# A change to a kernel

A Trainium2 kernel in raw Bass. Each change is traced through the code before it is run; then its result is given, and at the end why.

## The inputs

From the reference program:

~~~python
D_MODEL = 1024
BATCH = 1
SEQ = 256
DEPTH = 2
N_MIXERS = 2
N_ATTN_LAYERS = (DEPTH + 1) // 2
N_GDN_LAYERS = DEPTH // 2
D_FF = 2816
NORM_EPS = 1e-6
ATTN_Q_HEADS = 16
ATTN_KV_HEADS = 4
ATTN_HEAD_DIM = 64
ATTN_GROUP = ATTN_Q_HEADS // ATTN_KV_HEADS
WINDOW = 128
ATTN_BLOCK = 128
ROPE_DIM = ATTN_HEAD_DIM // 4
ROPE_THETA = 500000.0
ATTN_Q_W = ATTN_Q_HEADS * ATTN_HEAD_DIM
ATTN_KV_W = ATTN_KV_HEADS * ATTN_HEAD_DIM
ATTN_IN = ATTN_Q_W + 2 * ATTN_KV_W
GDN_HEADS = 8
GDN_DK = 128
GDN_DV = 128
GDN_CONV = 4
GDN_CHUNK = 64
GDN_QK_W = GDN_HEADS * GDN_DK
GDN_V_W = GDN_HEADS * GDN_DV
GDN_CONV_W = 2 * GDN_QK_W + GDN_V_W
GDN_IN = GDN_CONV_W + GDN_V_W + 2 * GDN_HEADS
kernel_name = "hybrid_swa_sink_gdn_macaron"
_drawn_inputs = setup_inputs
def setup_inputs(seed: int = 0) -> dict:
    key = jax.random.key(seed)
    ks = jax.random.split(key, 24)
    f32 = jnp.float32
    def nrm(k, shape, fan_in):
        return jax.random.normal(k, shape, f32) * (fan_in ** -0.5)
    def gain(k, shape):
        return 1.0 + 0.05 * jax.random.normal(k, shape, f32)
    x = jax.random.normal(ks[0], (BATCH, SEQ, D_MODEL), f32)
    positions = (jnp.arange(SEQ, dtype=jnp.int32)[None, :]
                 + jax.random.randint(ks[1], (BATCH, 1), 0, 4096, dtype=jnp.int32))
    dt = jnp.exp(jax.random.uniform(ks[17], (N_GDN_LAYERS, GDN_HEADS), f32, np.log(1e-3), np.log(1e-1)))
    return {
        "x": x,
        "positions": positions,
        "ffn1_norm": gain(ks[2], (DEPTH, D_MODEL)),
        "ffn1_w_gate_up": nrm(ks[3], (DEPTH, D_MODEL, 2 * D_FF), D_MODEL),
        "ffn1_w_down": nrm(ks[4], (DEPTH, D_FF, D_MODEL), D_FF),
        "mix_norm": gain(ks[5], (DEPTH, D_MODEL)),
        "ffn2_norm": gain(ks[6], (DEPTH, D_MODEL)),
        "ffn2_w_gate_up": nrm(ks[7], (DEPTH, D_MODEL, 2 * D_FF), D_MODEL),
        "ffn2_w_down": nrm(ks[8], (DEPTH, D_FF, D_MODEL), D_FF),
        "attn_w_in": nrm(ks[9], (N_ATTN_LAYERS, D_MODEL, ATTN_IN), D_MODEL),
        "attn_b_in": 0.02 * jax.random.normal(ks[10], (N_ATTN_LAYERS, ATTN_IN), f32),
        "attn_sinks": jax.random.normal(ks[11], (N_ATTN_LAYERS, ATTN_Q_HEADS), f32),
        "attn_w_out": nrm(ks[12], (N_ATTN_LAYERS, ATTN_Q_W, D_MODEL), ATTN_Q_W),
        "attn_b_out": 0.02 * jax.random.normal(ks[13], (N_ATTN_LAYERS, D_MODEL), f32),
        "gdn_w_in": nrm(ks[14], (N_GDN_LAYERS, D_MODEL, GDN_IN), D_MODEL),
        "gdn_conv_w": nrm(ks[15], (N_GDN_LAYERS, GDN_CONV, GDN_CONV_W), GDN_CONV),
        "gdn_A_log": jnp.log(jax.random.uniform(ks[16], (N_GDN_LAYERS, GDN_HEADS), f32, 1.0, 16.0)),
        "gdn_dt_bias": dt + jnp.log(-jnp.expm1(-dt)),
        "gdn_norm_w": gain(ks[18], (N_GDN_LAYERS, GDN_DV)),
        "gdn_w_out": nrm(ks[19], (N_GDN_LAYERS, GDN_V_W, D_MODEL), GDN_V_W),
        "final_norm": gain(ks[20], (D_MODEL,)),
    }
def setup_inputs(seed=0):
    import zlib
    import numpy as np
    out = dict(_drawn_inputs(seed))
    spreads = {}
    factors = {'gdn_norm_w': 2.681}
    for name, (base, spread) in spreads.items():
        noise = np.random.default_rng([zlib.crc32(name.encode()), seed]).standard_normal(out[name].shape)
        drawn = base * np.exp(spread * noise) if base else spread * noise
        out[name] = __import__('jax').numpy.asarray(drawn.astype(out[name].dtype))
    for name, factor in factors.items():
        out[name] = (out[name] * factor).astype(out[name].dtype)
    return out
~~~

## The kernel

This version passes the check below. Parts that the changes do not touch are left out, as marked.

~~~python
from contextlib import ExitStack
import numpy as np
import concourse.bass as bass
from concourse import mybir
ALU = mybir.AluOpType
ACT = mybir.ActivationFunctionType
F32 = mybir.dt.float32
F32R = mybir.dt.float32r
BF16 = mybir.dt.bfloat16
I32 = mybir.dt.int32
AX = mybir.AxisListType.X
P = 128
D = 1024
SEQ = 256
TT = SEQ // P
KT = D // P
DFF = 2816
FC = 256
NCH = DFF // FC
EPS = 1e-6
BANK = 512
# ... lines 22 to 39 left out
U_FFN = [0] * 4
U_FFN[0] = 0
U_ATT = U_FFN[0] + FFN_UNITS
U_ATT_OUT = U_ATT + ATT_IN_UNITS
U_FFN[1] = U_ATT_OUT + OUT_UNITS
U_FFN[2] = U_FFN[1] + FFN_UNITS
U_GDN = U_FFN[2] + FFN_UNITS
U_GDN_OUT = U_GDN + GDN_IN_UNITS
U_FFN[3] = U_GDN_OUT + OUT_UNITS
# ... lines 49 to 54 stand in the diff
GATE_6, GATE_G, GATE_SUMS = 5, 9, 11
NORM_ROWS, CONV_ROWS = 2 * 3 * KT, CONV * 3 * D // P
def norm_col(e, kt):
    return (e % 3) * 2 * KT + (e // 3) * KT + kt
# ... lines 59 to 62 left out
RSTD_FFN, RSTD_ATT, RSTD_GDN, RSTD_FINAL = [1, 3, 4, 6], 2, 5, 6
# ... lines 64 to 111 left out
def build(nc, x, positions, ffn1_norm, ffn1_w_gate_up, ffn1_w_down, mix_norm, ffn2_norm,
# ... lines 113 to 116 left out
    with ctx:
# ... lines 118 to 123 left out
        xT = sb("xT", [P, KT, 2, SEQ], F32R)
        xT_hi, xT_lo = xT[:, :, 0, :], xT[:, :, 1, :]
# ... lines 126 to 129 left out
        ident = sb("ident", [P, P])
        rstd_rows = sb("rstd_rows", [P, TT, P])
# ... lines 132 to 137 left out
        rstd = sb("rstd", [P, TT])
# ... lines 139 to 141 left out
        with ExitStack() as ffn_mem:
            hT_hi = sb("hT_hi", [P, DFF // P * SEQ], F32R, ffn_mem)
            hT_lo = sb("hT_lo", [P, DFF // P * SEQ], F32R, ffn_mem)
            silu_g = [sb(f"silu_g{i}", [P, TT, FC], F32, ffn_mem) for i in range(2)]
            h_row = [sb(f"h_row{i}", [P, TT, FC], F32, ffn_mem) for i in range(2)]
# ... lines 147 to 177 left out
        with ExitStack() as gdn_mem:
# ... lines 179 to 195 left out
            with ExitStack() as early:
                wba_hi = sb("wba_hi", [P, KT, P], F32R, early)
                wba_lo = sb("wba_lo", [P, KT, P], F32R, early)
                ba_T = sb("ba_T", [P, SEQ], F32, early)
                wba = sb("wba", [P, KT, 2 * GH], F32, early)
# ... lines 201 to 204 left out
                X = [sb(f"X{t}", [P, HG, P], F32, late) for t in range(TT)]
                XT = [sb(f"XT{t}", [P, HG, P], F32, late) for t in range(TT)]
            AT = [y_sb[:, t, D // 2:D].rearrange("p (h n) -> p h n", h=HG) for t in range(TT)]
# ... lines 208 to 230 stand in the diff
        first_split = sem("first_split")
        part_hi = sem("part_hi")
        part_split = sem("part_split")
        hi_ready = sem("hi_ready")
        split_ready = sem("split_ready")
        unit_done = sem("unit_done")
# ... lines 237 to 244 left out
        rows_psum = sem("rows_psum")
        rows_ready = sem("rows_ready")
        early_hi = sem("early_hi")
        early_lo = sem("early_lo")
        xT_psum = sem("xT_psum")
        xT_hi_ready = sem("xT_hi_ready")
        xT_lo_ready = sem("xT_lo_ready")
        ssq_ready = sem("ssq_ready")
        inv_ready = sem("inv_ready")
        rstd_ready = sem("rstd_ready")
# ... lines 255 to 257 left out
        silu_ready = sem("silu_ready")
        h_ready = sem("h_ready")
        b_copied = sem("b_copied")
        g_summed = sem("g_summed")
        g_scaled = sem("g_scaled")
        u_summed = sem("u_summed")
        g_silu = sem("g_silu")
        h_cols = sem("h_cols")
        hT_psum = sem("hT_psum")
        hT_hi_ready = sem("hT_hi_ready")
        hT_lo_ready = sem("hT_lo_ready")
# ... lines 269 to 350 left out
        O_ssq = sem("O_ssq")
        O_final = sem("O_final")
        final_loaded = sem("final_loaded")
# ... lines 354 to 362 stand in the diff
        def block_columns(ap, b, odd):
            return ap.rearrange("p (n h b) -> p n h b", h=2, b=b)[:, :, odd, :]
        def even_odd(ap, odd):
# ... lines 366 to 380 left out
        def looped(i):
            return not isinstance(i, int)
# ... lines 383 to 386 left out
        def _(sp):
            def load(u0, i, src):
                if u0 >= RING or looped(i):
                    wait_split(sp, u0 - RING, i)
                for half in range(2):
                    dst, s = src(half)
                    sp.dma_start(dst(w_raw[u0 % RING]), s).then_inc(raw_loaded[u0 % RING], 16)
# ... lines 394 to 409 left out
            def ffn(f, w_gu, w_down):
                u = U_FFN[f]
                if f:
                    for kh in range(2):
                        gate_up(u + kh, 0, w_gu, kh, 0)
                def two_chunks(i):
                    for c in range(2):
# ... lines 417 to 423 stand in the diff
                at = slice(half * BANK, (half + 1) * BANK)
                sp.dma_start(x_sb[:, t, at], x[0, t * P:(t + 1) * P, at]).then_inc(x_loaded[t][half], 16)
            def load_R(g):
                if g:
                    sp.wait_ge(g_fill, FILLS_G * (g - 1) + FILL_O + TT)
                else:
                    sp.wait_ge(cum_stored, 16)
                for t in range(TT):
                    r = cum_dram[t * GH + HG * g:t * GH + HG * (g + 1), :].rearrange("(o h) n -> o (h n)", o=1)
                    sp.dma_start(Lm[t][:].rearrange("p h n -> p (h n)"),
                                 r.broadcast_to([P, HG * P])).then_inc(R_loaded[t], 16)
# ... lines 435 to 465 left out
            for t in range(TT):
                for half in range(2):
                    at = slice(half * BANK, (half + 1) * BANK)
                    if (t, half) != (1, 0):
                        sp.wait_ge(y_ready[t][half], 1)
                        sp.dma_start(out[0, t * P:(t + 1) * P, at], y_sb[:, t, at]).then_inc(out_stored, 16)
            sp.wait_ge(out_stored, 16 * 2 * TT)
        @block.gpsimd
        def _(pool):
# ... lines 475 to 482 left out
            pool.wait_ge(unit_done, U_ATT)
# ... lines 484 to 508 left out
            pool.wait_ge(unit_done, U_GDN)
# ... lines 510 to 576 left out
            pool.wait_ge(rstd_ready, RSTD_FINAL + 1)
# ... lines 578 to 581 left out
        def _(act):
            def split_hi(u0, i=0):
                act.wait_ge(raw_loaded[u0 % RING], raw_wait(u0, i))
                if u0 >= RING:
                    act.wait_ge(unit_done, u0 - RING + 1 + 4 * i)
                act.activation(w_hi[u0 % RING][:], w_raw[u0 % RING][:], ACT.Copy).then_inc(hi_ready, 1)
            def parts_hi(u0):
                for j in range(4):
                    act.wait_ge(part_loaded[u0][j], 16)
                    at = slice(j * BANK, (j + 1) * BANK)
                    act.activation(w_hi[u0][:, at], w_raw[u0][:, at], ACT.Copy).then_inc(
                        part_hi if j < 3 else hi_ready, 1)
            def piece_hi_part(n, j):
                u0 = U_ATT + n
                act.wait_ge(raw_loaded[u0 % RING], raw_wait(u0, 0))
                act.wait_ge(unit_done, u0 - RING + 1)
                at = slice(j * BANK, (j + 1) * BANK)
                act.activation(w_hi[u0 % RING][:, at], w_raw[u0 % RING][:, at], ACT.Copy).then_inc(
# ... lines 600 to 602 left out
            def root(n, cols=slice(0, TT)):
                act.wait_ge(inv_ready, n)
                act.activation(rstd[:, cols], inv_ms[:, cols], ACT.Sqrt).then_inc(rstd_ready, 1)
            def enter_hi(e, ns=range(4)):
                for n in ns:
                    t, half = quarters(e)[n]
                    act.wait_ge(xT_psum, 4 * e + n + 1)
                    for j in range(4):
                        kt = 4 * half + j
                        z = act.activation(xT_hi[:, kt, t * P:(t + 1) * P], enter_bank(e, n, j), ACT.Copy,
# ... lines 613 to 638 stand in the diff
                        z = act.activation(to[:, m, :], banks[2 * k + m][:, SEQ:2 * SEQ], ACT.Copy)
                    z.then_inc(b_copied, 1)
                split_hi(u + 4, i)
                act.wait_ge(g_scaled, n + 2 * i)
                act.activation(silu_g[j % 2][:], silu_g[j % 2][:], ACT.Silu).then_inc(g_silu, 1)
                split_hi(u + 5, i)
                act.wait_ge(h_cols, n + 2 * i)
                act.activation(hT_hi[:, bass.ds((j + 2 * i) * BANK, BANK)],
                               h_row[j % 2][:].rearrange("p m n -> p (m n)"), ACT.Copy).then_inc(hT_hi_ready, 1)
            def ffn(f):
# ... lines 649 to 658 left out
                split_hi(u + RING - 1)
                if f == 3:
                    act.wait_ge(unit_done, U_FFN[3])
# ... lines 662 to 678 stand in the diff
                    if f == 0 and d == 0:
                        act.dma_start(pos_i[:], positions.rearrange("o (t p) -> p (o t)", p=P),
                                      allow_slow_non_contiguous=True).then_inc(pos_loaded, 16)
# ... lines 682 to 685 left out
            for n, w in enumerate([ffn1_norm, mix_norm, ffn2_norm]):
                act.dma_start(norm_rows[n * 2 * KT:(n + 1) * 2 * KT, :],
# ... lines 688 to 691 left out
            act.activation(norm_cols[:], bank[7][:, 0:NORM_ROWS], ACT.Copy).then_inc(cols_ready, 1)
            act.wait_ge(cols_ready, 1)
            act.wait_ge(xT_psum, 1)
            for j in range(4):
# ... lines 696 to 700 left out
                act.activation(w_hi[0][:, at], w_raw[0][:, at], ACT.Copy).then_inc(first_hi if j < 3 else hi_ready, 1)
            ffn(0)
            enter_hi(E_ATT)
            act.wait_ge(unit_done, U_ATT)
            act.dma_start(b_in[:], attn_b_in[0:1, :].broadcast_to([P, 3 * BANK])).then_inc(a_loaded, 16)
            act.dma_start(b_out[:], attn_b_out[0:1, :].broadcast_to([P, D])).then_inc(a_loaded, 16)
            act.dma_start(sink[:], attn_sinks[0:1, :].broadcast_to([P, HQ])).then_inc(a_loaded, 16)
# ... lines 708 to 712 left out
            def att_evac(f, dst, src):
                act.wait_ge(a_fill, f + 1)
                act.activation(dst, src, ACT.Copy).then_inc(a_evac, 1)
# ... lines 716 to 726 left out
            for s in range(STEPS + 3):
                for n, (c, t) in enumerate(OUTS):
                    if s == HI_STEP[n]:
                        act.wait_ge(oT_psum, n + 1)
                        act.activation(a_oT_hi[:, 4 * c:4 * c + 4, t * P:(t + 1) * P],
                                       bank[2 * c + t][:].rearrange("p (k n) -> p k n", k=4),
                                       ACT.Copy).then_inc(o_hi_ready, 1)
# ... lines 734 to 765 left out
            enter_hi(E_GDN)
            for t in range(TT):
                square(E_GDN, t, x_sb[:, t, :], y_sb[:, t, :])
            act.wait_ge(unit_done, U_GDN)
            act.dma_start(wba[:], gdn_w_in[0].rearrange("(t p) n -> p t n", p=P)[:, :, 4 * D:4 * D + 2 * GH]
                          ).then_inc(g_loaded, 16)
            act.dma_start(head_vec[:, 0, :], gdn_A_log[0:1, :].broadcast_to([P, GH])).then_inc(g_loaded, 16)
            act.dma_start(head_vec[:, 1, :], gdn_dt_bias[0:1, :].broadcast_to([P, GH])).then_inc(g_loaded, 16)
# ... lines 774 to 782 stand in the diff
            def conv_products(g, part):
                n = 4 * g + part
                if g and part == 0:
                    split_hi(U_GDN + 2 * n + 4)
# ... lines 787 to 797 left out
            def split_hi_part(u0, j):
                act.wait_ge(raw_loaded[u0 % RING], raw_wait(u0, 0))
                act.wait_ge(unit_done, u0 - RING + 1)
# ... lines 801 to 804 left out
            def conv_silu(g, part):
                act.wait_ge(conv_sum, HG * (3 * g + part + 1))
                act.activation(cT[part][:], cT[part][:], ACT.Silu).then_inc(conv_ready, 1)
# ... lines 808 to 814 left out
            def g_copy(g, f, dst):
                act.wait_ge(g_fill, FILLS_G * g + f + 1)
                act.activation(dst, bank[4 + f % 2][:].rearrange("p (h n) -> p h n", h=HG),
                               ACT.Copy).then_inc(g_evac_act, 1)
            def copy(ready, value, dst, b, signal):
                act.wait_ge(ready, value)
                act.activation(dst, bank[b][:].rearrange("p (h n) -> p h n", h=HG), ACT.Copy).then_inc(signal, 1)
            for g in range(NG):
                def b_and_a():
                    act.wait_ge(ba_psum, 1)
                    act.activation(ba_T[:], bank[6][:, 0:SEQ], ACT.Copy).then_inc(ba_ready, 1)
# ... lines 826 to 841 left out
                if g == 0:
# ... lines 843 to 849 left out
                    act.activation(cum_T[:], bank[3][0:TT * GH, 0:P], ACT.Copy).then_inc(cum_ready, 1)
# ... lines 851 to 871 left out
                def z_gate(t):
                    if g:
                        act.wait_ge(O_final, TT * g)
                    act.activation(y_sb[:, t, 0:HG * DK].rearrange("p (h n) -> p h n", h=HG), bank[t][:].rearrange("p (h n) -> p h n", h=HG),
                                   ACT.Silu, scale=rstd[:, t:t + 1]).then_inc(z_silu, 1)
# ... lines 877 to 887 left out
                for n in range(1, nl):
                    for t in range(TT):
                        act.wait_ge(XT_psum, TT * ((nl - 1) * g + n - 1) + t + 1)
                        act.activation(XT[t][:, 0:2, :], bank[XT_BANK[t]][:, 0:2 * P].rearrange("p (h n) -> p h n", h=2),
                                       ACT.Copy).then_inc(XT_copied, 1)
# ... lines 893 to 916 left out
                for t in range(TT):
                    act.wait_ge(g_fill, FILLS_G * g + FILL_O + t + 1)
                    act.activation(g_oT_hi[:, HG * g:HG * (g + 1), t * P:(t + 1) * P],
                                   bank[4 + t][:].rearrange("p (h n) -> p h n", h=HG),
                                   ACT.Copy).then_inc(o_hi_ready, 1)
# ... lines 922 to 929 left out
            def final_scale(t, half):
                at = slice(half * BANK, (half + 1) * BANK)
                act.wait_ge(rstd_ready, RSTD_FINAL + t + 1)
                act.wait_ge(xw_ready, 2 * t + half + 1)
                act.activation(y_sb[:, t, at], y_sb[:, t, at], ACT.Copy,
                               scale=rstd[:, t:t + 1]).then_inc(y_ready[t][half], 1)
# ... lines 936 to 946 left out
        def _(dve):
# ... lines 948 to 952 left out
            def split_lo(u0, i=0):
                dve.wait_ge(hi_ready, u0 + 1 + 4 * i)
                dve.tensor_tensor(w_lo[u0 % RING][:], w_raw[u0 % RING][:], w_hi[u0 % RING][:].bitcast(F32),
                                  ALU.subtract).then_inc(split_ready, 1)
            def parts_lo(u0):
                for j in range(4):
# ... lines 959 to 963 left out
                    dve.tensor_tensor(w_lo[u0][:, at], w_raw[u0][:, at], w_hi[u0][:, at].bitcast(F32),
                                      ALU.subtract).then_inc(part_split if j < 3 else split_ready, 1)
            def piece_lo_part(n, j):
                u0 = U_ATT + n
                at = slice(j * BANK, (j + 1) * BANK)
# ... lines 969 to 972 left out
                z = dve.tensor_tensor(w_lo[u0 % RING][:, at], w_raw[u0 % RING][:, at],
                                      w_hi[u0 % RING][:, at].bitcast(F32), ALU.subtract)
                if j == 3:
# ... lines 976 to 982 stand in the diff
                    dve.wait_ge(acc_done, 3 * (e - 1) + n + 1)
                else:
                    dve.wait_ge(unit_done, RESIDUAL_UNIT[e - 1])
                dve.scalar_tensor_tensor(x_sb[:, t, half * BANK:(half + 1) * BANK], bank[acc[t][half]][:],
                                         factor, x_sb[:, t, half * BANK:(half + 1) * BANK],
# ... lines 988 to 995 stand in the diff
                    kt = 4 * half + j
                    z = dve.scalar_tensor_tensor(
                        xT_lo[:, kt, t * P:(t + 1) * P], enter_bank(e, n, j),
                        norm_cols[:, norm_col(e, kt):norm_col(e, kt) + 1],
# ... lines 1000 to 1026 stand in the diff
                    z = dve.tensor_tensor(g[:, m, :], banks[m][:, 0:SEQ], g[:, m, :], ALU.add)
                z.then_inc(g_summed, 1)
                dve.wait_ge(g_summed, n + 2 * i)
                dve.tensor_tensor(g[:], g[:], rstd_rows[:].rearrange("p t n -> p (t n)").unsqueeze(1).broadcast_to(
                    [P, 2, SEQ]), ALU.mult).then_inc(g_scaled, 1)
                dve.wait_ge(b_copied, 2 * n + 4 * i)
                for m in range(2):
                    z = dve.tensor_tensor(h[:, m, :], banks[2 + m][:, 0:SEQ], h[:, m, :], ALU.add)
                z.then_inc(u_summed, 1)
                split_lo(u + 4, i)
                dve.wait_ge(u_summed, n + 2 * i)
                dve.wait_ge(g_silu, n + 2 * i)
                dve.scalar_tensor_tensor(h[:], h[:], 0.5, g[:], ALU.mult, ALU.mult).then_inc(h_cols, 1)
                split_lo(u + 5, i)
                dve.wait_ge(hT_hi_ready, NCH * f + j + 1 + 2 * i)
                at = bass.ds((j + 2 * i) * BANK, BANK)
# ... lines 1043 to 1049 stand in the diff
                    enter_lo(e, 0, range(2, 4))
                    enter_lo(e, 1, range(2))
                    residual(e, 2, factor)
                    enter_lo(e, 1, range(2, 4))
                    residual(e, 3, factor)
                    enter_lo(e, 2)
                    enter_lo(e, 3)
                    split_lo(PHASE_UNIT[e] + 2)
                elif e:
                    for n in range(3):
                        residual(e, n, factor)
                    enter_lo(e, 0)
                    enter_lo(e, 1)
                    residual(e, 3, factor)
                    enter_lo(e, 2)
                    enter_lo(e, 3)
                    split_lo(PHASE_UNIT[e] + 2)
                else:
                    enter_lo(e, 1)
                    enter_lo(e, 2)
                    parts_lo(1)
                    enter_lo(e, 3)
                    parts_lo(2)
                inverse_rms(TT * (e + 1))
            def ffn(f, factor):
                u = U_FFN[f]
# ... lines 1076 to 1088 stand in the diff
                    if f == 0 and d == 3:
                        angles()
            def angles():
                dve.wait_ge(pos_loaded, 16)
# ... lines 1093 to 1109 left out
            for j in range(4):
# ... lines 1111 to 1120 left out
                else:
                    z.then_inc(xT_lo_ready, 1)
                    dve.wait_ge(hi_ready, 1)
                dve.tensor_tensor(w_lo[0][:, at], w_raw[0][:, at], w_hi[0][:, at].bitcast(F32),
                                  ALU.subtract).then_inc(first_split if j < 3 else split_ready, 1)
# ... lines 1126 to 1131 left out
            dve.wait_ge(unit_done, U_ATT + 2)
            dve.wait_ge(a_zero, 1)
            dve.wait_ge(rstd_ready, RSTD_ATT)
# ... lines 1135 to 1157 left out
            def q_bias(c, tiles=range(TT)):
                if c and tiles == (0,):
                    dve.wait_ge(q_tile, 1)
                else:
                    dve.wait_ge(unit_done, U_ATT + 4 + 2 * c)
# ... lines 1163 to 1435 left out
            dve.wait_ge(rstd_ready, RSTD_FINAL + 2)
# ... lines 1437 to 1440 left out
        def _(pe):
            def products(out_ap, a, b, start, stop, **kw):
                pe.matmul(out_ap, a[0], b[0], start=start, stop=False, **kw)
                pe.matmul(out_ap, a[0], b[1], start=False, stop=False, **kw)
                return pe.matmul(out_ap, a[1], b[0], start=False, stop=stop, **kw)
# ... lines 1446 to 1448 left out
            def ring(u0, at):
                return w_hi[u0 % RING][:, at], w_lo[u0 % RING][:, at]
            def enter(e, n):
                t, half = quarters(e)[n]
                if e == 0:
                    pe.wait_ge(x_loaded[t][half], 16)
                else:
                    pe.wait_ge(resid_ready, 4 * (e - 1) + n + 1)
                for j in range(4):
                    kt = 4 * half + j
                    z = pe.transpose(enter_bank(e, n, j), x_sb[:, t, kt * P:(kt + 1) * P], ident[:])
                z.then_inc(xT_psum, 1)
            def in_unit(u0, i, kh, banks, e=None):
                by_parts = u0 < FIRST and not looped(i)
                if not by_parts:
                    wait_split(pe, u0, i)
                for t in range(TT):
                    if e is not None and (e or kh or t):
                        pe.wait_ge(xT_lo_ready, 4 * e + quarters(e).index((t, kh)) + 1)
                    for j in range(4):
                        if by_parts and t == 0:
                            if j < 3 and u0 == 0:
                                pe.wait_ge(first_split, j + 1)
                            elif j < 3:
                                pe.wait_ge(part_split, 3 * (u0 - 1) + j + 1)
                            else:
                                wait_split(pe, u0)
                        z = products(bank[banks[t]][:], x_of(4 * kh + j, t), ring(u0, slice(j * BANK, (j + 1) * BANK)),
                                     start=(kh == 0 and j == 0), stop=(kh == 1 and j == 3))
                        if e == 0 and kh == 0 and t == 0 and j != 1:
                            enter(e, max(j, 1))
                    if t == TT - 1:
                        z.then_inc(unit_done, 1)
# ... lines 1482 to 1492 stand in the diff
                    if not by_parts:
                        wait_split(pe, u0, i)
                    for q in range(4):
                        if by_parts and q < 3:
# ... lines 1497 to 1519 stand in the diff
                                         h_row[0][:, t, k * P:(k + 1) * P], ident[:])
                z.then_inc(hT_psum, 1)
            def out_unit(u0, d, n, operand, ready, e, acc=ACC, halfway=None, skip=False):
                wait_split(pe, u0 + d)
                for m, (t, half) in enumerate(quarters(e)):
# ... lines 1525 to 1527 left out
                    for j in range(2):
                        kt = 2 * d + j
# ... lines 1530 to 1532 left out
                        if d == n - 1 and m == 2 and j == 0 and e != 6:
                            enter(e, 0)
                    if m == 3:
                        z.then_inc(unit_done, 1)
                    elif d == n - 1:
                        z.then_inc(acc_done, 1)
                        if m == 2 and e != 6:
                            enter(e, 1)
            def hT(kt, t):
# ... lines 1542 to 1561 stand in the diff
            pe.wait_ge(ident_ready, 1)
            warm(14)
            pe.wait_ge(rows_loaded, 16 * 3)
            pe.transpose(bank[7][:, 0:NORM_ROWS], norm_rows, ident[0:NORM_ROWS, 0:NORM_ROWS]).then_inc(cols_psum, 1)
            enter(0, 0)
# ... lines 1567 to 1577 left out
            def q_part(ms):
                for m in ms:
# ... lines 1580 to 1587 left out
                    elif m > 7 and j == 3:
                        z.then_inc(unit_done, 1)
# ... lines 1590 to 1669 left out
            for d in range(2):
                for j in range(2):
                    z = out_part(1, 0, d, j)
                z.then_inc(unit_done, 1)
                if d == 0:
                    o_transposes_att(len(OUTS) - 1)
            for d in range(2, OUT_UNITS):
                out_unit(U_ATT_OUT, d, OUT_UNITS, att_o,
                         lambda kt, t: pe.wait_ge(o_lo_ready, 2 * (kt // HALF_PAIRS) + t + 1), E_FFN[1], ATT_ACC)
# ... lines 1679 to 1696 left out
            def channel_unit(u0, kh, banks, e=None, part=range(4 * HG)):
                wait_split(pe, u0)
                if e is not None:
                    pe.wait_ge(xT_lo_ready, 4 * e + quarters(e).index((TT - 1, kh)) + 1)
                for m in part:
                    h, j = m // 4, m % 4
                    kt = 4 * kh + j
                    z = products(bank[banks[h // 2]][:, (h % 2) * SEQ:(h % 2 + 1) * SEQ],
                                 ring(u0, slice(j * BANK + h * P, j * BANK + (h + 1) * P)),
                                 (xT_hi[:, kt, :], xT_lo[:, kt, :]),
                                 start=(kt == 0 and h % 2 == 0), stop=(kt == KT - 1),
# ... lines 1708 to 1727 stand in the diff
                        z = products(bank[banks[h // 2]][:, (h % 2) * SEQ:(h % 2 + 1) * SEQ],
                                     ring(u0, slice(j * BANK + h * P, j * BANK + (h + 1) * P)),
                                     (xT_hi[:, kt, :], xT_lo[:, kt, :]),
                                     start=(kt == 0 and h % 2 == 0), stop=(kt == KT - 1), skip_group_check=True)
                    if j == 3:
                        z.then_inc(unit_done, 1)
                    elif kh == 0 and j < 2:
                        enter(E_GDN, 2 + j)
            def by_quarters(u0, banks, part):
                for m in part:
# ... lines 1738 to 1742 left out
                    if m == 4 * HG - 1:
                        z.then_inc(unit_done, 1)
# ... lines 1745 to 1747 left out
            def out_piece(m):
# ... lines 1749 to 1756 left out
                products(bank[ACC[1][half]][:, piece * (BANK // 2):(piece + 1) * (BANK // 2)], gdn_o(j, 1),
                         ring(U_GDN_OUT, slice(at, at + BANK // 2)), start=(j == 0 and piece == 0), stop=False,
                         skip_group_check=True)
# ... lines 1760 to 1936 left out
~~~

## The check

Each version is built for the chip and then run in the instruction-level simulator with its race detector on. The run must end, and the outputs must be finite and agree with the reference within bounds. A version can fail by a data race, a semaphore race, a deadlock, NaN or inf, wrong values, a read of memory that it has not written, or a refusal by the build. The simulator fills memory that was never written with NaN and refuses most reads of bytes that still belong to an earlier tile. The race detector takes semaphore waits and drains, with what follows from them, as order. Queue order serves between TensorE's matmuls and transposes, except in the row-tile case below; on another engine it does not order a compute instruction's write after an earlier compute instruction's read, whatever the distance. It also counts as data races, when nothing orders them, two engines on one PSUM bank and 32-partition quadrant, reads included; two matmuls from different row tiles of one tiling mode into one bank and quadrant; and two Pool instructions in which different Q7 cores both read or both write the same 16 partitions, the cores being counted from each operand's start partition. A wait on an engine's compute instruction covers its earlier compute instructions. Most reads of SBUF or PSUM bytes last written under another tensor's name are refused, padding included.

## Change 1, to the kernel above

~~~diff
--- before.py
+++ after.py
@@ -49,6 +49,7 @@
 U_END = U_FFN[3] + FFN_UNITS
 E_FFN, E_ATT, E_GDN = [0, 2, 3, 5], 1, 4
 ROWS_FFN, ROWS_GDN = [1, 2, 3, 5], 4
+BY_HALVES = {2: 0, 3: 1, 4: 2, 5: 3}
 GDN_COLS = [part * D + g * HG * DK for g in range(NG) for part in range(4)]
 ATT_COLS = [D, 0, BANK]
 A_LOADS, G_LOADS = 3, 4
@@ -208,23 +209,25 @@
             X_of = [[X[t], Lm[t]] for t in range(TT)]
         bank = [ctx.enter_context(nc.psum_tensor(f"bank{i}", [P, BANK], F32)) for i in range(8)]
         FIRST_BANKS = [4, 0, 1, 3]
-        ENTER_BANKS = {0: (4, 6), 1: (4, 2), 2: (4, 2), 3: (4, 6), 5: (4, 2)}
-        FIRST_CHUNK = [(2, 3), (6, 7), (2, 3), (6, 7)]
-        CHUNKS = [[(6, 7, 0, 1), (2, 3, 4, 5)], [(0, 1, 2, 3), (4, 5, 6, 7)],
-                  [(6, 7, 0, 1), (2, 3, 4, 5)], [(0, 1, 2, 3), (4, 5, 6, 7)]]
+        ENTER_BANKS = {0: (4, 6), 1: (4, 2)}
+        FIRST_CHUNK = (2, 3)
+        CHUNKS = [(2, 3, 4, 5), (6, 7, 0, 1)]
         ACC = [(6, 7), (0, 1)]
         ATT_ACC = [(6, 0), (7, 1)]
-        FFN_ACC = [(2, 0), (3, 1)]
-        ACC_OF = [None, ACC, ATT_ACC, FFN_ACC, ACC, ACC, FFN_ACC]
+        ROWS_BANK = 6
+        def acc_of(e):
+            return ATT_ACC if e == E_FFN[1] else ACC
         def enter_bank(e, n, j):
             t, half = quarters(e)[n]
             if e == E_GDN:
                 return bank[((4, 5), (6, 0), (4, 4), (5, 5))[n][j // 2]][:, j * P:(j + 1) * P]
             if e == 0 and n == 0:
                 return bank[FIRST_BANKS[j]][:, 0:P]
+            if e in E_FFN[1:]:
+                return bank[acc_of(e)[t][half]][:, j * P:(j + 1) * P]
             return bank[ENTER_BANKS[e][t] + half][:, j * P:(j + 1) * P]
-        def chunk_banks(f, j):
-            return [bank[b] for b in CHUNKS[f][0 if j % 2 else 1]]
+        def chunk_banks(j):
+            return [bank[b] for b in CHUNKS[j % 2]]
         raw_loaded = [sem(f"raw_loaded{i}") for i in range(RING)]
         part_loaded = [[sem(f"part_loaded{u}_{j}") for j in range(4)] for u in range(FIRST)]
         first_hi = sem("first_hi")
@@ -354,9 +357,10 @@
         xw_ready = sem("xw_ready")
         y_ready = [[sem(f"y_ready{t}_{half}") for half in range(2)] for t in range(TT)]
         out_stored = sem("out_stored")
-        def rounds(eng, body):
-            body(0)
-            with eng.Fori(1, (NCH - 1) // 2) as i:
+        def rounds(eng, f, body):
+            if f == 0:
+                body(0)
+            with eng.Fori(1 if f == 0 else 0, (NCH - 1) // 2) as i:
                 body(i)
         def wait_split(eng, u0, i=0):
             eng.wait_ge(split_ready, u0 + 1 + 4 * i)
@@ -417,7 +421,7 @@
                         for kh in range(2):
                             if u + 2 + 2 * c + kh >= FIRST or looped(i):
                                 gate_up(u + 2 + 2 * c + kh, i, w_gu, kh, 2 * i + 1 + c)
-                rounds(sp, two_chunks)
+                rounds(sp, f, two_chunks)
                 for d in range(DOWN_UNITS):
                     rows(u + GU_UNITS + d, w_down, d)
             def load_x(t, half):
@@ -613,26 +617,29 @@
                                            scale=norm_cols[:, norm_col(e, kt):norm_col(e, kt) + 1])
                         if j == 3:
                             z.then_inc(xT_hi_ready, 1)
-                        elif e == E_GDN and n < 2 and j == 1:
+                        elif e in BY_HALVES and n < 2 and j == 1:
                             z.then_inc(early_hi, 1)
-            def first_chunk(f):
-                u = U_FFN[f]
-                act.wait_ge(unit_done, u + 2)
-                for t in range(TT):
-                    act.activation(silu_g[0][:, t, :], bank[FIRST_CHUNK[f][t]][:, 0:FC], ACT.Silu,
+            def first_chunk():
+                act.wait_ge(unit_done, 2)
+                for t in range(TT):
+                    act.activation(silu_g[0][:, t, :], bank[FIRST_CHUNK[t]][:, 0:FC], ACT.Silu,
                                    scale=rstd[:, t:t + 1]).then_inc(silu_ready, 1)
-                split_hi(u + 4)
-                split_hi(u + 5)
-            def first_hT_hi(f):
-                act.wait_ge(rows_psum, ROWS_FFN[f])
-                act.activation(rstd_rows[:], bank[FIRST_CHUNK[f][0]][:, 0:TT * P].rearrange("p (t n) -> p t n", t=TT),
+                split_hi(4)
+                split_hi(5)
+            def copy_rows(n, b):
+                act.wait_ge(rows_psum, n)
+                act.activation(rstd_rows[:], bank[b][:, 0:TT * P].rearrange("p (t n) -> p t n", t=TT),
                                ACT.Copy).then_inc(rows_ready, 1)
-                act.wait_ge(hT_psum, f + 1)
+            def first_hT_hi():
+                copy_rows(ROWS_FFN[0], FIRST_CHUNK[0])
+                act.wait_ge(hT_psum, 1)
                 act.activation(hT_hi[:, 0:BANK], bank[4][:], ACT.Copy).then_inc(hT_hi_ready, 1)
             def gate_chunk(f, j, i):
-                u, n, banks = U_FFN[f] + 2 * j, (NCH - 1) * f + j, chunk_banks(f, j)
+                u, n, banks = U_FFN[f] + 2 * j, NCH * f + j, chunk_banks(j)
                 act.wait_ge(unit_done, u + 2 + 4 * i)
-                if f or j > 1 or looped(i):
+                if j == 0:
+                    act.wait_ge(hT_lo_ready, NCH * f)
+                elif f or j > 1 or looped(i):
                     act.wait_ge(hT_lo_ready, NCH * f + j - 1 + 2 * i)
                 for k, to in enumerate((silu_g[j % 2], h_row[j % 2])):
                     for m in range(2):
@@ -662,17 +669,20 @@
                     act.dma_start(final_w[:], final_norm.rearrange("(o n) -> o n", o=1).broadcast_to([P, D])
                                   ).then_inc(final_loaded, 16)
                 root(RSTD_FFN[f])
-                act.wait_ge(rstd_ready, RSTD_FFN[f])
-                first_chunk(f)
-                if f == 0:
+                if f:
+                    copy_rows(ROWS_FFN[f], ROWS_BANK)
+                    gate_chunk(f, 0, 0)
+                else:
+                    act.wait_ge(rstd_ready, RSTD_FFN[0])
+                    first_chunk()
                     act.wait_ge(cols_psum, 2)
                     act.activation(conv_cols[:], bank[5][:, 0:CONV_ROWS], ACT.Copy).then_inc(conv_cols_ready, 1)
                 def two_chunks(i):
                     if not looped(i):
-                        first_hT_hi(f)
+                        first_hT_hi()
                     gate_chunk(f, 1, i)
                     gate_chunk(f, 2, i)
-                rounds(act, two_chunks)
+                rounds(act, f, two_chunks)
                 for d in range(DOWN_UNITS - 1):
                     if u + GU_UNITS + d + RING < U_END:
                         split_hi(u + GU_UNITS + d + RING)
@@ -774,9 +784,7 @@
             act.dma_start(norm_w[:], gdn_norm_w[0:1, :].broadcast_to([P, DK])).then_inc(g_loaded, 16)
             split_hi(U_GDN + RING - 1)
             root(RSTD_GDN)
-            act.wait_ge(rows_psum, ROWS_GDN)
-            act.activation(rstd_rows[:], bank[7][:, 0:TT * P].rearrange("p (t n) -> p t n", t=TT),
-                           ACT.Copy).then_inc(rows_ready, 1)
+            copy_rows(ROWS_GDN, 7)
             act.wait_ge(wba_zero, 1)
             act.wait_ge(g_loaded, 16 * G_LOADS)
             act.activation(wba_hi[:, :, 0:2 * GH], wba[:], ACT.Copy).then_inc(wba_hi_ready, 1)
@@ -976,7 +984,7 @@
                     z.then_inc(split_ready, 1)
             def residual(e, n, factor):
                 t, half = quarters(e)[n]
-                acc = ACC_OF[e]
+                acc = acc_of(e)
                 if e - 1 in E_FFN:
                     factor = rstd[:, t:t + 1]
                 if n < 3:
@@ -988,8 +996,8 @@
                                          ALU.mult, ALU.add).then_inc(resid_ready, 1)
             def enter_lo(e, n, js=range(4)):
                 t, half = quarters(e)[n]
-                if e == E_GDN and js[-1] < 2:
-                    dve.wait_ge(early_hi, n + 1)
+                if e in BY_HALVES and js[-1] < 2:
+                    dve.wait_ge(early_hi, 2 * BY_HALVES[e] + n + 1)
                 else:
                     dve.wait_ge(xT_hi_ready, 4 * e + n + 1)
                 for j in js:
@@ -1000,27 +1008,26 @@
                         xT_hi[:, kt, t * P:(t + 1) * P].bitcast(F32), ALU.mult, ALU.subtract)
                     if j == 3:
                         z.then_inc(xT_lo_ready, 1)
-                    elif e == E_GDN and n % 2:
+                    elif e in BY_HALVES and n % 2:
                         z.then_inc(early_lo, 1)
             def inverse_rms(count, cols=slice(0, TT)):
                 dve.wait_ge(ssq_ready, count)
                 after(dve.tensor_scalar(mean_sq[:, cols], ssq[:, cols], 1.0 / D, EPS, ALU.mult, ALU.add))
                 dve.reciprocal(inv_ms[:, cols], mean_sq[:, cols]).then_inc(inv_ready, 1)
-            def first_chunk(f):
-                u = U_FFN[f]
-                for t in range(TT):
-                    dve.wait_ge(silu_ready, TT * f + t + 1)
-                    dve.scalar_tensor_tensor(h_row[0][:, t, :], bank[FIRST_CHUNK[f][t]][:, FC:2 * FC], 0.5,
+            def first_chunk():
+                for t in range(TT):
+                    dve.wait_ge(silu_ready, t + 1)
+                    dve.scalar_tensor_tensor(h_row[0][:, t, :], bank[FIRST_CHUNK[t]][:, FC:2 * FC], 0.5,
                                              silu_g[0][:, t, :], ALU.mult, ALU.mult).then_inc(h_ready, 1)
-                split_lo(u + 4)
-                split_lo(u + 5)
-            def first_hT_lo(f):
-                dve.wait_ge(hT_hi_ready, NCH * f + 1)
+                split_lo(4)
+                split_lo(5)
+            def first_hT_lo():
+                dve.wait_ge(hT_hi_ready, 1)
                 dve.tensor_tensor(hT_lo[:, 0:BANK], bank[4][:], hT_hi[:, 0:BANK].bitcast(F32),
                                   ALU.subtract).then_inc(hT_lo_ready, 1)
-                dve.wait_ge(rows_ready, ROWS_FFN[f])
+                dve.wait_ge(rows_ready, ROWS_FFN[0])
             def gate_chunk(f, j, i):
-                u, n, banks = U_FFN[f] + 2 * j, (NCH - 1) * f + j, chunk_banks(f, j)
+                u, n, banks = U_FFN[f] + 2 * j, NCH * f + j, chunk_banks(j)
                 g, h = silu_g[j % 2], h_row[j % 2]
                 dve.wait_ge(b_copied, 2 * n - 1 + 4 * i)
                 for m in range(2):
@@ -1043,7 +1050,7 @@
                 dve.tensor_tensor(hT_lo[:, at], h[:].rearrange("p m n -> p (m n)"), hT_hi[:, at].bitcast(F32),
                                   ALU.subtract).then_inc(hT_lo_ready, 1)
             def enter(e, factor):
-                if e == E_GDN:
+                if e in BY_HALVES:
                     for n in range(2):
                         residual(e, n, factor)
                     enter_lo(e, 0, range(2))
@@ -1076,13 +1083,17 @@
                 enter(E_FFN[f], factor)
                 split_lo(u + RING - 1)
                 dve.wait_ge(rstd_ready, RSTD_FFN[f])
-                first_chunk(f)
+                if f:
+                    dve.wait_ge(rows_ready, ROWS_FFN[f])
+                    gate_chunk(f, 0, 0)
+                else:
+                    first_chunk()
                 def two_chunks(i):
                     if not looped(i):
-                        first_hT_lo(f)
+                        first_hT_lo()
                     gate_chunk(f, 1, i)
                     gate_chunk(f, 2, i)
-                rounds(dve, two_chunks)
+                rounds(dve, f, two_chunks)
                 for d in range(DOWN_UNITS - 2):
                     if u + GU_UNITS + d + RING < U_END:
                         split_lo(u + GU_UNITS + d + RING)
@@ -1482,11 +1493,11 @@
                     if e and kh == 0:
                         enter(e, 2 + t)
             def gate_chunk(f, j, i):
-                u, n, banks = U_FFN[f] + 2 * j, (NCH - 1) * f + j, chunk_banks(f, j)
+                u, n, banks = U_FFN[f] + 2 * j, NCH * f + j, chunk_banks(j)
                 if looped(i):
                     pe.wait_ge(h_cols, n - 2 + 2 * i)
                 elif j == 2:
-                    pe.wait_ge(hT_lo_ready, NCH * f + 1)
+                    pe.wait_ge(hT_lo_ready, 1)
                 for kh in range(2):
                     u0 = u + kh
                     by_parts = u0 < FIRST and not looped(i)
@@ -1497,23 +1508,43 @@
                             pe.wait_ge(part_split, 3 * (u0 - 1) + q + 1)
                         elif by_parts:
                             wait_split(pe, u0)
-                        kt = 4 * kh + q
-                        for m in range(4):
-                            w = ring(u0, slice(q * BANK + m * P, q * BANK + (m + 1) * P))
-                            pe.matmul(banks[m][:], w[0], xT[:, kt, :, :].rearrange("p s n -> p (s n)"),
-                                      start=(kt == 0), stop=False, skip_group_check=True)
-                            z = pe.matmul(banks[m][:, SEQ:2 * SEQ], w[1], xT_hi[:, kt, :], start=False,
-                                          stop=(kt == KT - 1), skip_group_check=True)
+                        z = channel_step(u0, 4 * kh + q, banks)
                     z.then_inc(unit_done, 1)
                     if j == 1 and kh == 0 and not looped(i):
-                        first_transposes(f)
-            def first_transposes(f):
-                pe.wait_ge(rstd_ready, RSTD_FFN[f])
-                pe.wait_ge(h_ready, TT * (f + 1))
-                for t in range(TT):
-                    z = pe.transpose(bank[FIRST_CHUNK[f][0]][:, t * P:(t + 1) * P], rstd[:, t:t + 1].broadcast_to([P, P]),
-                                     ident[:])
+                        first_transposes()
+            def channel_step(u0, kt, banks):
+                for m in range(4):
+                    w = ring(u0, slice(kt % 4 * BANK + m * P, kt % 4 * BANK + (m + 1) * P))
+                    pe.matmul(banks[m][:], w[0], xT[:, kt, :, :].rearrange("p s n -> p (s n)"),
+                              start=(kt == 0), stop=False, skip_group_check=True)
+                    z = pe.matmul(banks[m][:, SEQ:2 * SEQ], w[1], xT_hi[:, kt, :], start=False,
+                                  stop=(kt == KT - 1), skip_group_check=True)
+                return z
+            def transposed_rstd(n, b):
+                pe.wait_ge(rstd_ready, n)
+                for t in range(TT):
+                    z = pe.transpose(bank[b][:, t * P:(t + 1) * P], rstd[:, t:t + 1].broadcast_to([P, P]), ident[:])
                 z.then_inc(rows_psum, 1)
+            def entered_chunk(f):
+                e, u = E_FFN[f], U_FFN[f]
+                for kh in range(2):
+                    wait_split(pe, u + kh)
+                    for q in range(4):
+                        if kh and q == 3:
+                            transposed_rstd(RSTD_FFN[f], ROWS_BANK)
+                        if q < 3:
+                            pe.wait_ge(early_lo, 6 * BY_HALVES[e] + 3 * kh + q + 1)
+                        else:
+                            pe.wait_ge(xT_lo_ready, 4 * e + 2 * kh + 2)
+                        z = channel_step(u + kh, 4 * kh + q, chunk_banks(0))
+                        if q == 3:
+                            z.then_inc(unit_done, 1)
+                        elif kh == 0 and q < 2:
+                            enter(e, 2 + q)
+                pe.wait_ge(rows_ready, ROWS_FFN[f])
+            def first_transposes():
+                pe.wait_ge(h_ready, TT)
+                transposed_rstd(RSTD_FFN[0], FIRST_CHUNK[0])
                 for k in range(2):
                     for t in range(TT):
                         z = pe.transpose(bank[4][:, k * SEQ + t * P:k * SEQ + (t + 1) * P],
@@ -1542,20 +1573,22 @@
                 at = slice(kt * SEQ + t * P, kt * SEQ + (t + 1) * P)
                 return hT_hi[:, at], hT_lo[:, at]
             def ffn(f, e_next):
-                for kh in range(2):
-                    in_unit(U_FFN[f] + kh, 0, kh, FIRST_CHUNK[f], E_FFN[f])
-                if f == 0:
+                if f:
+                    entered_chunk(f)
+                else:
+                    for kh in range(2):
+                        in_unit(kh, 0, kh, FIRST_CHUNK, E_FFN[0])
                     pe.wait_ge(conv_loaded, 16)
                     pe.transpose(bank[5][:, 0:CONV_ROWS], conv_rows,
                                  ident[0:CONV_ROWS, 0:CONV_ROWS]).then_inc(cols_psum, 1)
                 def two_chunks(i):
                     gate_chunk(f, 1, i)
                     gate_chunk(f, 2, i)
-                rounds(pe, two_chunks)
-                pe.wait_ge(h_cols, (NCH - 1) * (f + 1) - 1)
+                rounds(pe, f, two_chunks)
+                pe.wait_ge(h_cols, NCH * f + NCH - 2)
                 for d in range(DOWN_UNITS):
                     out_unit(U_FFN[f] + GU_UNITS, d, DOWN_UNITS, hT,
-                             lambda kt, t: pe.wait_ge(hT_lo_ready, NCH * f + kt // 2 + 1), e_next, ACC_OF[e_next])
+                             lambda kt, t: pe.wait_ge(hT_lo_ready, NCH * f + kt // 2 + 1), e_next)
             def warm(count):
                 for n in range(count):
                     pe.transpose(bank[5][:, 0:P], ident[:], ident[:])
@@ -1708,20 +1741,14 @@
                                  skip_group_check=True)
                     if m == 4 * HG - 1:
                         z.then_inc(unit_done, 1)
-            def rstd_in_rows():
-                pe.wait_ge(rstd_ready, RSTD_GDN)
-                for t in range(TT):
-                    z = pe.matmul(bank[7][:, t * P:(t + 1) * P], rstd[:, t:t + 1].broadcast_to([P, P]), ident[:],
-                                  start=True, stop=True)
-                z.then_inc(rows_psum, 1)
             def entered_channel_unit(u0, kh, banks):
                 wait_split(pe, u0)
                 for j in range(4):
                     kt = 4 * kh + j
                     if kh and j == 3:
-                        rstd_in_rows()
+                        transposed_rstd(RSTD_GDN, 7)
                     if j < 3:
-                        pe.wait_ge(early_lo, 3 * kh + j + 1)
+                        pe.wait_ge(early_lo, 6 * BY_HALVES[E_GDN] + 3 * kh + j + 1)
                     else:
                         pe.wait_ge(xT_lo_ready, 4 * E_GDN + 2 * kh + 2)
                     for h in range(HG):
~~~

### Trace

1. The hunks in order.
- `BY_HALVES` maps phases 2, 3, 4, 5 to slots 0..3 of `early_hi` and `early_lo`.
- Banks: `CHUNKS` is (2,3,4,5) for even j and (6,7,0,1) for odd j. `FFN_ACC` goes, and `acc_of` gives `ATT_ACC` for e=2 and `ACC` otherwise. FFN entries at e=2, 3, 5 transpose into their own accumulator bank. `ROWS_BANK` is 6.
- `rounds`: for f>0 the `Fori` runs 0..4 with no peeled trip (SP, ACT, DVE, PE).
- ACT: `early_hi` is raised for all BY_HALVES phases, `copy_rows` is new, n = NCH*f+j, and `gate_chunk(f, 0, 0)` runs for f>0.
- DVE: `early_hi` and `early_lo` offsets, the halves-style `enter` for e=2..5, and `gate_chunk(f,0,0)`.
- PE: `channel_step`, `transposed_rstd`, `entered_chunk`, a new `h_cols` wait before down, and the GDN rstd done by transpose instead of matmul.

2. Counts, with NCH=11.
- f=0 has gate chunks n=1..10, f=1 has n=11..21, f=2 has 22..32 and f=3 has 33..43, so the sequence is contiguous. `b_copied` (2 per chunk) reaches 2n after chunk n, matching `2 * n - 1` and `2 * n`.
- `h_cols` before down is `NCH * f + NCH - 2` = 9, 20, 31, 42, one below each last chunk. The old value for f=0 was 10-1 = 9, which agrees.
- `hT_hi_ready` and `hT_lo_ready` still gain 11 per f, with chunk j giving 11f+j+1.
- `early_hi`: 2 per phase. The waits are 1,2 (e=2), 3,4, 5,6, 7,8 (e=5).
- `early_lo`: n=1 and n=3 each raise at j=0,1,2, giving 6 per phase. PE waits 6k+1..6k+3 for kh=0 and 6k+4..6k+6 for kh=1, with `xT_lo_ready` 4e+2 and 4e+4. This fits quarters ordered (0,0),(1,0),(0,1),(1,1), as the passing GDN phase already needs; `quarters` is left out.
- `rows_psum` and `rows_ready`: order f0, f1, f2, GDN, f3 = 1,2,3,4,5, matching `ROWS_FFN` and `ROWS_GDN`.
- The peeling: `raw_wait` and the f>0 trip 0 of the SP loop. `load` waits `wait_split(sp, u0 - RING, i)`, and u0 ≥ RING for f>0, so the wait values are unchanged. `raw_wait` itself is left out.

3. Is a bank entered in place while its residual is still being read? `enter(e, n)` waits `resid_ready` 4(e-1)+n+1, raised by the DVE read of `bank[acc[t][half]]` for that same quarter. That wait closes it. At e=2, `acc_of` gives `ATT_ACC`, the value the attention `out_unit` is passed. At e=3 both sides use `ACC`, by `acc=ACC` and `acc_of`.

4. Do ACT and DVE meet on one entry bank? ACT's `enter_hi(e, n)` reads j=0..3, all from the single bank `acc_of(e)[t][half]`, and raises `early_hi` after j=1 for n<2. DVE's `enter_lo(e, 0, range(2))` waits only on `early_hi` 2k+1, then reads `enter_bank(e, 0, 0)` and `(e, 0, 1)`.
- For GDN the table `((4, 5), (6, 0), ...)[n][j // 2]` puts j=0,1 and j=2,3 in different banks, so DVE reads bank 4 while ACT reads bank 5.
- For e=2, n=0 is quarter (0,0), and `ATT_ACC[0][0]` = 6 for all four j. DVE reads bank 6 columns 0:256 while ACT still reads bank 6 columns 256:512, on all 128 partitions.
- The two residuals ahead of that DVE read wait on `acc_done`, a PE count, which says nothing about ACT's j=2,3. The first wait on `xT_hi_ready` 4e+1 = 9 is in `enter_lo(e, 0, range(2, 4))`, after the reads.
- In the other direction, ACT's j=2 and j=3 copies carry no wait on DVE.

5. Does the check count this? It lists two engines on one PSUM bank and quadrant as a race, reads included. The Trainium skill, page "PSUM — Partial Sum Buffer", states that a ScalarE read with a VectorE read on one bank and quadrant collides even at disjoint columns. The pair is unordered on every schedule. The same pattern repeats for n=1 (`enter_lo(e, 1, range(2))`, bank 7 at e=2), and at e=3 and e=5 (banks 6 and 0). One doubt remains: the ACT call `enter_hi` for FFN phases lies in lines 649 to 658, left out. The increments it must make for DVE's `early_hi` waits come from the printed function, so the overlap follows from printed lines.

6. Does anything fail before e=2? For f=0:
- `chunk_banks(1)` = (6,7,0,1) and `chunk_banks(2)` = (2,3,4,5), identical to the old `CHUNKS[0]`. `FIRST_CHUNK` is (2,3) as before.
- `first_transposes` swaps the order of the `rstd_ready` and `h_ready` waits, but both precede the transposes into bank 2.
- The j==2 wait is `hT_lo_ready` 1, equal to the old NCH*0+1.
- e=1 keeps `ENTER_BANKS` (4,2) and `ACC`.
Phases 0 and 1 are unaltered, so execution reaches e=2 intact.

7. Build legality. `transposed_rstd` uses a broadcast fp32 operand into fp32 PSUM, the form of the old `first_transposes`. `gate_chunk(f, 0, 0)` passes an integer to `bass.ds`, as the old peeled `body(0)` did. `looped(i)` is true from trip 0 of `Fori(0, 5)`. No SBUF tensor is added.

8. Remaining places.
- Chunk 0 on banks 2..5 at f=1. PE's first `channel_step` waits `early_lo` 1, downstream of DVE's earlier work. Whether the attention readers of banks 2..5 are covered depends on lines left out.
- `ROWS_BANK` 6 is written at kh=1, q=3, after `early_lo` 6k+6. That covers DVE's reads of quarters 0..2, which themselves followed `xT_hi_ready`. Bank 6 is quarter 0 in both ACC tables, so this closes.
- Chunk 1 writes 6,7,0,1 after `xT_lo_ready` 4e+4 and `rows_ready`, covering entry reads and ACT's rows copy.
- Loop trip 0, j=2: n-2 = 11f is chunk 0's `h_cols`, which frees banks 2..5. For j=1, 11f-1 is already met. Trip 4, j=2 waits 11f+8, which is chunk 8.
- ACT j=0 waits `hT_lo_ready` 11f, covering the last reads of `h_row[0]` and `silu_g[0]`.
- `rstd_rows` is rewritten after `rows_psum`, downstream of all earlier DVE chunk reads through `early_lo`.
- Deadlock: `enter(e, 2)` follows `early_lo` 6k+1, which needs only quarters 0 and 1, entered in `out_unit`. DVE's residual 2 and 3 precede the waits on them. `rstd_ready` comes after `inverse_rms`, which needs `enter_lo(e, 3)` and `split_lo(PHASE_UNIT[e] + 2)`, none waiting on the final PE step. No cycle appears.

9. Weighing. The counts agree, no cycle was found, and phases 0 and 1 are unchanged. The first fault is at entry of e=2: DVE's `enter_lo(2, 0, range(2))` reads bank 6 after `early_hi` alone, unordered against ACT's reads of the same bank for j=2,3. It holds on every schedule and recurs at e=3 and e=5. The forecast is a PSUM bank conflict reported as a data race.

Verdict before the run: it fails with a data race (chance of passing: 5 in 100).

### Result

The version failed with a data race.

~~~text
PsumBankConflict: PSUM bank conflict (core 0): DVE READ(bank6) and the earlier Activation READ(bank6) both use PSUM bank 6, partitions 0-31, and nothing orders them: the earlier instruction is Activation instruction #245 and engine DVE is only synchronized with Activation instructions through #243.
Prior Instruction I-1276 : ACT Activation out=[dt.float32r@xT_set+1536:[[4096, 128], [1, 128]]] in=[dt.float32@bank6_set+384:[[512, 128], [1, 128]], 0, dt.float32@norm_cols_set+35:[[48, 128], [1, 1]], 0] func=ActivationFunctionType.Copy  update:S[xT_hi_ready]++1
Current Instruction I-2622 : DVE TensorScalarPtr wait:S[early_hi]>=1 out=[dt.float32r@xT_set+256:[[4096, 128], [1, 128]]] in=[dt.float32@bank6_set:[[512, 128], [1, 128]], dt.float32@norm_cols_set+32:[[48, 128], [1, 1]], dt.float32@xT_set:[[4096, 128], [1, 128]]] op0=AluOpType.mult reverse0=False op1=AluOpType.subtract reverse1=False apply_transpose=False is_tensor_scalar_addr=False is_scalar_tensor_tensor=True is_tensor_tensor_scan=False negate_second_output=False 
~~~

## Trying a fix

Step 4 of the trace found this fault. DVE I-2622 reads `bank6_set` after `early_hi` 1; ACT I-1276 reads offset 384, the j=3 copy, and raises `xT_hi_ready`. DVE is ordered only through ACT #243, while the conflicting read is #245. The first reads of quarters 0 and 1 at e=2, 3 and 5 need the full-quarter signal.

~~~diff
--- before.py
+++ after.py
@@ -997,5 +997,5 @@
             def enter_lo(e, n, js=range(4)):
                 t, half = quarters(e)[n]
-                if e in BY_HALVES and js[-1] < 2:
+                if e == E_GDN and js[-1] < 2:
                     dve.wait_ge(early_hi, 2 * BY_HALVES[e] + n + 1)
                 else:
~~~

`xT_hi_ready` at 4e+n+1 follows all four ACT reads of the quarter, so DVE enters the FFN bank afterwards, for both quarters and all three phases. GDN keeps its split banks and its `early_hi` counts 5 and 6. `early_lo` still releases PE by steps. ACT's copies need no DVE step of the same quarter, so no cycle arises. The remaining risk is a hidden fault in omitted bank users or in `quarters`, which outweighs any risk in the wait itself. Chance of passing: 84 in 100.

The patched version passed the check.

The run confirms that the wait on `xT_hi_ready` closes the conflict, and no second fault showed; it was not on a chip, and e=3 and e=5 were not tested alone. The patch cures the fault, giving up DVE's reads of j=0,1 during ACT's j=2,3 in the FFN phases; `early_lo` stays. A split in `enter_bank` is another place. "ACT's copies need no DVE step of the same quarter" is false: `enter` waits `resid_ready`, though that residual comes earlier.

## Why change 1 failed

Two engines on one PSUM bank and quadrant must be ordered, reads included. The rule comes from the check and from the Trainium skill, page "PSUM — Partial Sum Buffer". In the passing kernel only GDN waited on `early_hi`, protected by its table indexed `[n][j // 2]`; the FFN entries waited on `xT_hi_ready`. On a chip, that page says, overlapping reads raise `PSUM_COLLISION` and mostly return wrong data even at disjoint columns (not run).

The trace in hindsight. Step 4 decided it, and step 5 supplied the rule. The message settles step 5's doubt, since ACT does run `enter_hi` at e=2, and bank 6 agrees with quarter (0,0) coming first. Steps 2 and 4 rested on the left-out `quarters`, step 2 also on `raw_wait`. Step 8's clause that DVE's reads of quarters 0..2 "themselves followed `xT_hi_ready`" is false for j=0,1 of quarters 0 and 1, which followed `early_hi` alone, as step 4 says; its conclusion on `ROWS_BANK` holds, since DVE waits on `xT_hi_ready` before its j=2,3 reads, which precede `early_lo` 6k+6. Step 8 left the attention readers of banks 2..5 open; the patched version keeps those banks for chunk 0 and passed the check. The recurrences at n=1, e=3 and e=5 were not reported by any run; they follow from the same `enter_bank` line, and the patched wait covers them too. No separate second fault was named, and none showed.

To carry over. When an early, partial-progress semaphore such as `early_hi` is extended to new phases, list for each phase the PSUM bank the consumer engine reads after the early signal and the bank the producer engine still reads after raising it; where the two are the same bank and the accesses share a 32-partition quadrant, a wait must order them, even when both only read disjoint columns.
